# A change to a kernel

A Trainium2 kernel in Tile. Each change is traced through the code before it is run; then its result is given, and at the end why.

## The inputs

From the reference program:

~~~python
D_MODEL = 1024
BATCH = 1
SEQ = 1024
DEPTH = 2
PLE_DIM = 256
HEAD_DIM = 64
DA_HEADS = 4
DA_V = 2 * HEAD_DIM
DA_QK = DA_HEADS * 2 * HEAD_DIM
DA_WIDTH = DA_HEADS * DA_V
MLA_HEADS = 8
MLA_NOPE = 64
MLA_ROPE = 32
MLA_V = 64
MLA_Q_RANK = 256
MLA_KV_RANK = 128
MLA_WIDTH = MLA_HEADS * MLA_V
SW_HEADS = 8
SW_KV_HEADS = 2
SW_GROUP = SW_HEADS // SW_KV_HEADS
SW_WINDOW = 128
SW_WIDTH = SW_HEADS * HEAD_DIM
N_BRANCHES = 3
REL_BUCKETS = 32
REL_MAX_DIST = 128
BIAS_HEADS = DA_HEADS + SW_HEADS
Q_BLOCK = 128
ROPE_THETA = 10000.0
EPS = 1e-6
NEG = -1e30
IN_SIZES = (DA_QK, DA_QK, DA_WIDTH, DA_WIDTH,
            MLA_Q_RANK, MLA_KV_RANK, MLA_ROPE, MLA_WIDTH,
            SW_HEADS * HEAD_DIM, SW_KV_HEADS * HEAD_DIM, SW_KV_HEADS * HEAD_DIM, SW_WIDTH,
            N_BRANCHES * D_MODEL)
IN_TOTAL = sum(IN_SIZES)
kernel_name = "hybrid_diffattn_mla_swa_gated_merge"
_drawn_inputs = setup_inputs
def setup_inputs(seed: int = 0) -> dict:
    key = jax.random.key(seed)
    ks = jax.random.split(key, 24)
    f32 = jnp.float32
    def nrm(k, shape, scale):
        return jax.random.normal(k, shape, f32) * scale
    def gain(k, shape):
        return 1.0 + 0.05 * jax.random.normal(k, shape, f32)
    start = jax.random.randint(ks[2], (BATCH, 1), 0, 4096, dtype=jnp.int32)
    positions = start + jnp.arange(SEQ, dtype=jnp.int32)[None, :]
    return {
        "x": nrm(ks[0], (BATCH, SEQ, D_MODEL), 1.0),
        "p": nrm(ks[1], (DEPTH, BATCH, SEQ, PLE_DIM), 1.0),
        "positions": positions,
        "rel_bias": nrm(ks[3], (REL_BUCKETS, BIAS_HEADS), 0.3),
        "norm_pre": gain(ks[4], (DEPTH, D_MODEL)),
        "norm_post": gain(ks[5], (DEPTH, D_MODEL)),
        "w_in": nrm(ks[6], (DEPTH, D_MODEL, IN_TOTAL), D_MODEL ** -0.5),
        "da_lambda": nrm(ks[7], (DEPTH, 4, HEAD_DIM), 0.1),
        "da_subln": gain(ks[8], (DEPTH, DA_V)),
        "mla_q_norm": gain(ks[9], (DEPTH, MLA_Q_RANK)),
        "mla_w_qb": nrm(ks[10], (DEPTH, MLA_Q_RANK, MLA_HEADS * (MLA_NOPE + MLA_ROPE)), MLA_Q_RANK ** -0.5),
        "mla_kv_norm": gain(ks[11], (DEPTH, MLA_KV_RANK)),
        "mla_w_kvb": nrm(ks[12], (DEPTH, MLA_KV_RANK, MLA_HEADS * (MLA_NOPE + MLA_V)), MLA_KV_RANK ** -0.5),
        "sw_sinks": nrm(ks[13], (DEPTH, SW_HEADS), 0.5),
        "w_br_a": nrm(ks[14], (DEPTH, DA_WIDTH, D_MODEL), DA_WIDTH ** -0.5),
        "w_br_b": nrm(ks[15], (DEPTH, MLA_WIDTH, D_MODEL), MLA_WIDTH ** -0.5),
        "w_br_c": nrm(ks[16], (DEPTH, SW_WIDTH, D_MODEL), SW_WIDTH ** -0.5),
        "w_out": nrm(ks[17], (DEPTH, D_MODEL, D_MODEL), D_MODEL ** -0.5),
        "w_ple_gate": nrm(ks[18], (DEPTH, D_MODEL, D_MODEL), D_MODEL ** -0.5),
        "w_ple_proj": nrm(ks[19], (DEPTH, PLE_DIM, D_MODEL), PLE_DIM ** -0.5),
    }
def setup_inputs(seed=0):
    import zlib
    import numpy as np
    out = dict(_drawn_inputs(seed))
    spreads = {}
    factors = {'mla_q_norm': 6.614, 'mla_kv_norm': 3.902, 'sw_sinks': 8.0}
    for name, (base, spread) in spreads.items():
        noise = np.random.default_rng([zlib.crc32(name.encode()), seed]).standard_normal(out[name].shape)
        drawn = base * np.exp(spread * noise) if base else spread * noise
        out[name] = __import__('jax').numpy.asarray(drawn.astype(out[name].dtype))
    for name, factor in factors.items():
        out[name] = (out[name] * factor).astype(out[name].dtype)
    return out
~~~

## The kernel

This version passes the check below. Parts that the changes do not touch are left out, as marked.

~~~python
import math
from contextlib import ExitStack
import numpy as np
import concourse.bacc as _bacc
import concourse.bass as bass
import concourse.tile as tile
from concourse import mybir
from concourse.bass_utils import run_bass_kernel_spmd
F32 = mybir.dt.float32
F32R = mybir.dt.float32r
I32 = mybir.dt.int32
AF = mybir.ActivationFunctionType
ALU = mybir.AluOpType
AX = mybir.AxisListType
P = 128
S = 1024
D = 1024
DEPTH = 2
KT = D // P
PLE = 256
NEG = -1e30
EPS = 1e-6
FILL = (3, 2, 2, 1, 1, 5, 3)
BANKS = dict(mm=3, av=1, sc=2, tr=2)
OFF = dict(aq=0, ak=512, av=1024, az=1536, bq=2048, bkv=2304, bkr=2432, bz=2464,
           cq=2976, ck=3488, cv=3616, cz=3744, g=4256)
ROPE_INV = (
# ... lines 28 to 31 left out
TWO_PI = (6.283203125, -1.7762184143066406e-05, -5.5631971918046474e-08, -4.298538521657624e-12)
POW20_MOD = (0.3369140625, -8.803496893960983e-05)
PI_BELOW = 3.1415925
MLA_SCALE = 96.0 ** -0.5
def t5_bucket(n):
    if n < 16:
        return n
    return min(16 + int(math.log(n / 16) / math.log(8.0) * 16), 31)
def consts_main():
    c = np.zeros((P, 260), np.float32)
    c[:, 0:128] = np.eye(P, dtype=np.float32)
    q, j = np.arange(P)[:, None], np.arange(P)[None, :]
    c[:, 128:256] = np.where(j > q, np.float32(NEG), np.float32(0.0))
    for p in range(P):
        c[p, 256] = np.float32(ROPE_INV[p % 16])
    return c
class Builder:
    def __init__(self, tc, ctx, io):
        self.tc, self.nc, self.ctx, self.io = tc, tc.nc, ctx, io
        self.n = 0
    def uid(self, s):
        self.n += 1
        return f"{s}_{self.n}"
    def pool(self, name, ctx=None, **kw):
        kw.setdefault("bufs", 1)
        return (ctx or self.ctx).enter_context(self.tc.tile_pool(name=self.uid(name), **kw))
    def copy(self, eng, out, in_, scale=None):
        nc = self.nc
        if eng == "a":
# ... lines 61 to 64 left out
        else:
# ... lines 66 to 68 left out
            else:
                e.tensor_scalar(out, in_, scale, None, ALU.mult)
    def split(self, H, L, src, he="a", le="v", scale=None):
        nc = self.nc
        self.copy(he, H, src, scale)
        h = H.bitcast(F32)
        if scale is None:
            (nc.vector if le == "v" else nc.gpsimd).tensor_tensor(L, src, h, ALU.subtract)
        else:
            nc.vector.scalar_tensor_tensor(L, src, scale, h, ALU.mult, ALU.subtract)
    def keep(self, ins):
        return self.tc.keep_in_program_order(ins)
    def mm(self, ps, terms):
        n = len(terms)
        for i, (w, x) in enumerate(terms):
            self.nc.tensor.matmul(ps, w, x, start=i == 0, stop=i == n - 1)
    def setup(self):
# ... lines 86 to 92 left out
        self.ones = cp.tile([P, P], F32, name="ones")
        nc.vector.memset(self.ones, 1.0)
        self.eps = cp.tile([P, 1], F32, name="eps")
        nc.vector.memset(self.eps, EPS)
        nc.scalar.activation(pe.tile([P, 1], F32, name="root"), self.eps, AF.Sqrt)
        self.x0 = [pe.tile([P, D], F32, tag="x", bufs=8, name=self.uid("x")) for _ in range(8)]
        self.pe = pe
        cm = cp.tile([P, 260], F32, name="cm")
        pre = [cp.tile([P, 8], F32, name=f"pre{l}") for l in range(DEPTH)]
        self.pi = cp.tile([P, P], I32, name="pi")
        self.tb = pe.tile([P, 32, 12], F32, name="tb")
        self.W0 = []
        def load_x(t):
            nc.sync.dma_start(self.x0[t], io["x"][0, t * P:(t + 1) * P, :])
# ... lines 107 to 124 left out
        self.ps = self.pool("psum", space=bass.MemoryType.PSUM)
        self.dr = self.pool("dram", space=bass.MemoryType.DRAM)
        self.xT_d = self.dr.tile([D, S], F32, name="xT_d")
        self.o_d = {(l, b): self.dr.tile([512, S], F32, name=f"o_d{l}{b}")
                    for l in range(DEPTH) for b in "abc"}
        self.g_d = self.dr.tile([3 * D, S], F32, name="g_d")
        self.z_d = {(l, b): self.dr.tile([512, S], F32, name=f"z_d{l}{b}")
                    for l in range(DEPTH) for b in "abc"}
        self.bias_d = self.dr.tile([P, 12 * 384], F32, name="bias_d")
        self.rope_d = self.dr.tile([3, 16, S], F32, name="rope_d")
        self.r_d = {(l, b): self.dr.tile([n, S], F32, name=f"r_d{l}{b}")
                    for l in range(DEPTH) for b, n in (("a", 4), ("b", 8), ("c", 8))}
        self.vecs = [{"pre": pre[l]} for l in range(DEPTH)]
    def setup_vecs(self):
        nc, io, cp = self.nc, self.io, self.cp
        for l in range(DEPTH):
# ... lines 141 to 144 left out
            for nm, src, k in (("subln", io["da_subln"][l], 1), ("qn", io["mla_q_norm"][l], 2),
                               ("kvn", io["mla_kv_norm"][l], 1), ("post", io["norm_post"][l], 8)):
                t = cp.tile([P, k], F32, name=f"{nm}{l}")
# ... lines 148 to 150 left out
    def setup_lambda(self, tp):
        nc, io = self.nc, self.io
        for l in range(DEPTH):
            lm = tp.tile([P, 4, 64], F32, tag="lm", name=f"lm{l}")
# ... lines 155 to 157 left out
            pr = tp.tile([P, 2, 64], F32, tag="pr", name=f"pr{l}")
            lv = lm.rearrange("p (a b) d -> p a b d", b=2)
            nc.gpsimd.tensor_tensor(pr, lv[:, :, 0, :], lv[:, :, 1, :], ALU.mult)
            sm = tp.tile([P, 2], F32, tag="sm", name=f"sm{l}")
# ... lines 162 to 164 left out
            nlam = self.cp.tile([P, 1], F32, name=f"nlam{l}")
# ... lines 166 to 168 left out
            sub = self.cp.tile([P, 1], F32, name=f"sub{l}")
            nc.gpsimd.tensor_scalar(sub, self.vecs[l]["subln"], 1.0 - lam_init, None, ALU.mult)
            self.vecs[l]["sub"] = sub
    def setup_bias(self, tp):
# ... lines 173 to 176 left out
        G = tp.tile([P, 12, 384], F32, name="G")
# ... lines 178 to 186 left out
    def setup_trig(self, tp):
        nc, pi = self.nc, self.pi
        ang, v, k, d1, d0, a1 = (tp.tile([P, P], F32, name=n) for n in
                                 ("ang", "vv", "kk", "d1", "d0", "a1"))
        V = nc.vector
        def rnd(out, in_, step):
            m = 1.5 * 2.0 ** 23 * step
            V.tensor_scalar(out, in_, m, None, ALU.add)
            V.tensor_scalar(out, out, m, None, ALU.subtract)
        def fold(x, dc):
            for d, c in dc:
                V.scalar_tensor_tensor(x, d, -TWO_PI[c], x, ALU.mult, ALU.add)
# ... lines 199 to 218 left out
        tr = tp.tile([P, 3, P], F32, name="trig")
        sn = tp.tile([P, 2, P], F32, name="sincos")
# ... lines 221 to 226 left out
        self.cosT = self.cp.tile([P, 8, 2, 16], F32, name="cosT")
        self.sinT = self.cp.tile([P, 8, 2, 16], F32, name="sinT")
# ... lines 229 to 240 left out
    def load_raw(self, src, pool=None, bufs=2, tag="w"):
        kt, n = src.shape[0] // P, src.shape[1]
        raw = (pool or self.w).tile([P, kt, n], F32, tag=tag + "r", bufs=bufs, name=self.uid("wr"))
        self.nc.sync.dma_start(raw, src.rearrange("(k p) n -> p k n", p=P))
        return raw
    def load_w(self, src, arr=None, le="v", pool=None, bufs=2, tag="w"):
        pool = pool or self.w
        kt, n = src.shape[0] // P, src.shape[1]
        raw = self.W0.pop(0) if self.W0 else self.load_raw(src, pool, bufs, tag)
        if arr is not None:
            return arr(raw)
        H = pool.tile([P, kt, n], F32R, tag=tag + "H", bufs=bufs, name=self.uid("wH"))
        L = pool.tile([P, kt, n], F32R, tag=tag + "L", bufs=bufs, name=self.uid("wL"))
        with self.tc.high_priority():
            self.split(H, L, raw, he="a", le=le)
        return H, L
    def psum(self, tag):
        return self.ps.tile([P, 512], F32, tag=tag, bufs=BANKS[tag],
                            name=self.uid(tag))
    def group(self, ps, kts, stat, mov):
        terms = []
        for kt in range(kts):
            sH, sL = stat(kt)
            mH, mL = mov(kt)
            terms += [(sH, mH), (sH, mL), (sL, mH)]
        n = len(terms)
        for i, (w, x) in enumerate(terms):
            self.nc.tensor.matmul(ps, w, x, start=i == 0, stop=i == n - 1)
            if i % 6 == 5:
                yield
    def unit(self, W, kts, rhs, evac, c0=0, halves=(0, 1), m=P, tag="mm"):
        H, L = W
        for hf in halves:
            ps = self.psum(tag)
            yield from self.group(ps[:m], kts, lambda kt: (H[:, kt, c0:c0 + m], L[:, kt, c0:c0 + m]),
                                  lambda kt: rhs[hf][kt])
            with self.tc.high_priority():
                evac(hf, ps)
            yield
    def big_tiles(self):
        return [[tuple(self.big.tile([P, 512], F32R, tag="big", bufs=32, name=self.uid("big"))
                       for _ in range(2)) for kt in range(KT)] for hf in range(2)]
    def win(self, l, c, n=P):
        return self.io["w_in"][l][:, c:c + n]
    def later(self, *gens, front=False):
        gens = list(gens)
        if front:
            i = 1 if self.fillers and self.fillers[0] is self.started else 0
            self.fillers[i:i] = gens
        else:
            self.fillers += gens
        return gens
    def fill(self, n):
        while n > 0 and self.fillers:
            self.started = self.fillers[0]
            try:
                next(self.fillers[0])
                n -= 1
            except StopIteration:
                self.fillers.pop(0)
    def drain(self, *gens):
        if self.fillers and self.fillers[0] is self.started and self.started not in gens:
            gens = (self.started, *gens)
        for g in gens:
            for _ in g:
                pass
            if g in self.fillers:
                self.fillers.remove(g)
    @staticmethod
    def by_halves(*units):
        for hf in range(2):
            for u in units:
                for _ in range(5):
                    next(u)
        for u in units:
            next(u, None)
    def weave(self, gen, n):
        for _ in gen:
            self.fill(n)
    def sq_add(self, pool, st, src, eng="g"):
        nc = self.nc
        if st is None:
            acc = pool.tile([P, 512], F32, tag="acc", bufs=2, name=self.uid("acc"))
            nc.scalar.activation(acc, src, AF.Square)
            return acc
        sq = pool.tile([P, 512], F32, tag="sq", bufs=2, name=self.uid("sq"))
        nc.scalar.activation(sq, src, AF.Square)
        (nc.gpsimd if eng == "g" else nc.vector).tensor_tensor(st, st, sq, ALU.add)
        return st
    def rstd(self, pool, acc, n):
        nc = self.nc
        ps = self.psum("tr")
        for t in range(4):
            self.nc.tensor.matmul(ps[:, t:t + 1], acc[:, t * P:(t + 1) * P], self.ones[:, 0:1],
                             start=True, stop=True)
        st = pool.tile([P, 4], F32, tag="rs", bufs=2, name=self.uid("rs"))
        nc.scalar.activation(st, ps[:, 0:4], AF.Sqrt, bias=self.eps, scale=1.0 / n)
        nc.vector.reciprocal(st, st)
        dg = pool.tile([P, 4, P], F32, tag="dg", bufs=1, name=self.uid("dg"))
        rs = self.psum("tr")
        for t in range(4):
            nc.vector.tensor_scalar(dg[:, t], self.ident, st[:, t:t + 1], None, ALU.mult)
        for t in range(4):
            self.nc.tensor.matmul(rs[:, t * P:(t + 1) * P], self.ones, dg[:, t], start=True, stop=True)
        return rs
    def norm_split(self, pool, x, w, rs, H, L, he="a", le="v"):
        nc = self.nc
        m = pool.tile([P, 512], F32, tag="m", bufs=2, name=self.uid("m"))
        nc.vector.scalar_tensor_tensor(m, x, w, rs, ALU.mult, ALU.mult)
        self.split(H, L, m, he, le)
    def entry(self):
        nc = self.nc
        w = self.vecs[0]["pre"]
        self.hT = self.big_tiles()
        pl = self.pe
        for hf in range(2):
            xs = self.x0[hf * 4:hf * 4 + 4]
            for x in xs:
                sq = pl.tile([P, D], F32, tag="xsq", bufs=1, name=self.uid("xsq"))
                st = pl.tile([P, 2], F32, tag="xst", bufs=4, name=self.uid("xst"))
                nc.scalar.activation(sq, x, AF.Square, accum_out=st[:, 0:1])
                nc.scalar.activation(st[:, 0:1], st[:, 0:1], AF.Sqrt, bias=self.eps, scale=1.0 / D)
                nc.vector.reciprocal(st[:, 1:2], st[:, 0:1])
                nc.vector.tensor_scalar(x, x, st[:, 1:2], None, ALU.mult)
            for kt in range(KT):
                ps = self.psum("sc" if kt % 2 else "tr")
                for t in range(4):
                    self.nc.tensor.transpose(ps[:, t * P:(t + 1) * P], xs[t][:, kt * P:(kt + 1) * P],
                                        self.ident)
                H, L = self.hT[hf][kt]
                wk = w[:, kt:kt + 1]
                nc.scalar.activation(H, ps, AF.Copy, scale=wk)
                nc.vector.scalar_tensor_tensor(L, ps, wk, H.bitcast(F32), ALU.mult, ALU.subtract)
    def z_unit(self, l, b, j):
        W = self.load_w(self.win(l, OFF[b + "z"] + j * P))
        def evac(hf, ps):
            st = self.zp.tile([P, 512], F32, tag="zs", bufs=2, name=self.uid("zs"))
            self.copy("a", st, ps)
            self.nc.sync.dma_start(
                self.z_d[l, b][j * P:(j + 1) * P, hf * 512:(hf + 1) * 512], st)
        yield from self.unit(W, KT, self.hT, evac)
    def g_unit(self, l, bi, j):
        W = self.load_w(self.win(l, OFF["g"] + bi * D + j * P))
        def evac(hf, ps):
            st = self.zp.tile([P, 512], F32, tag="zs", bufs=2, name=self.uid("zs"))
            self.copy("a", st, ps)
            r0 = bi * D + j * P
            self.nc.sync.dma_start(self.g_d[r0:r0 + P, hf * 512:(hf + 1) * 512], st)
        yield from self.unit(W, KT, self.hT, evac)
    def stack_q(self, pool, l, c, tiles):
        W = self.load_w(self.win(l, c))
        def evac(hf, ps):
            sl = slice(hf * 512, hf * 512 + 512)
            for m in range(2):
                self.split(tiles[m][0:64, sl], tiles[m][64:128, sl], ps[m * 64:m * 64 + 64], scale=0.125)
        yield from self.unit(W, KT, self.hT, evac)
    def stack_k(self, pool, l, c, tiles, swapped):
        W = self.load_w(self.win(l, c))
        def evac(hf, ps):
            sl = slice(hf * 512, hf * 512 + 512)
            for m in range(2):
                self.split(tiles[m][0:64, sl], tiles[m][64:128, sl], ps[m * 64:m * 64 + 64])
                self.nc.sync.dma_start(swapped[m][0:64, sl].bitcast(F32), tiles[m][64:128, sl].bitcast(F32))
                self.nc.sync.dma_start(swapped[m][64:128, sl].bitcast(F32), tiles[m][0:64, sl].bitcast(F32))
        yield from self.unit(W, KT, self.hT, evac)
    def v_unit(self, pool, l, c, put):
        W = self.load_w(self.win(l, c))
        def evac(hf, ps):
            vT = pool.tile([P, 512], F32, tag="vT", bufs=1, name=self.uid("vT"))
            self.copy("a", vT, ps)
            tr = self.psum("tr")
            for t in range(4):
                self.nc.tensor.transpose(tr[:, t * P:(t + 1) * P], vT[:, t * P:(t + 1) * P], self.ident)
            put(hf, tr.rearrange("p (t d) -> p t d", t=4))
        yield from self.unit(W, KT, self.hT, evac)
    def put_rows(self, pool, l, b, R):
        n = R.shape[1]
        tr = self.psum("tr")
        self.nc.tensor.transpose(tr[:n, 0:P], R, self.ident)
        rt = self.zp.tile([n, P], F32, tag="rt", name=self.uid("rt"))
        self.nc.vector.tensor_copy(rt, tr[:n, 0:P])
        self.nc.sync.dma_start(self.r_d[l, b].rearrange("h (i p) -> (h i) p", p=P), rt)
    def wt_tiles(self, pool, bufs=2):
        return tuple(pool.tile([P, 512], F32R, tag=t, bufs=bufs, name=self.uid(t)) for t in ("wtH", "wtL"))
    def diag_tiles(self, pool):
        self.diag = [tuple(pool.tile([P, 512], F32R, name=self.uid("wd")) for _ in range(2))
                     for _ in range(2)]
        for t in self.diag:
            for x in t:
                self.nc.gpsimd.memset(x[:, 0:P].bitcast(F32), 0.0)
    def sw(self, l):
        nc = self.nc
        with ExitStack() as ctx:
            pl = self.pool("sw", ctx)
            sink = pl.tile([P, 8], F32, name=self.uid("sink"))
            nc.gpsimd.dma_start(sink, self.io["sw_sinks"][l:l + 1, :].to_broadcast([P, 8]))
            bias = pl.tile([P, 8, 256], F32, name=self.uid("swb"))
            nc.gpsimd.dma_start(bias, self.bias_ap(4, 8))
            pe = self.pool("swe", ctx, side="right")
            kA = [pe.tile([P, S], F32R, name=self.uid("kA")) for _ in range(2)]
            qs = [pe.tile([P, S], F32R, name=self.uid("q")) for _ in range(2)]
            kB = [pl.tile([P, S], F32R, name=self.uid("kB")) for _ in range(2)]
            qs += [pl.tile([P, S], F32R, name=self.uid("q")) for _ in range(6)]
            Vp = pl.tile([P, 2, 2, 4, P], F32R, name=self.uid("Vp"))
            self.sums = pl.tile([P, 8, 8], F32, name=self.uid("sums"))
            R = pl.tile([P, 8, 8], F32, name=self.uid("R"))
            def put(hf, tr):
                for g in range(2):
                    self.split(Vp[:, g, hf, :, 0:64], Vp[:, g, hf, :, 64:128],
                               tr[:, :, g * 64:(g + 1) * 64])
            self.by_halves(self.stack_k(pl, l, OFF["ck"], kA, kB),
                           self.stack_q(pl, l, OFF["cq"], qs[0:2]))
            self.drain(self.stack_q(pl, l, OFF["cq"] + P, qs[2:4]))
            self.drain(self.v_unit(pl, l, OFF["cv"], put))
            rest = self.later(self.stack_q(pl, l, OFF["cq"] + 2 * P, qs[4:6]),
                              self.stack_q(pl, l, OFF["cq"] + 3 * P, qs[6:8]), front=True)
            late = None
            for g in range(2):
                if g == 1:
                    self.drain(*rest)
                    if not l:
                        self.setup_vecs()
                        self.setup_lambda(pl)
                        self.setup_trig(pl)
                for i in range(8):
                    t = self.sw_tile(l, pl, g, i, bias, sink, qs, kA[g], kB[g], Vp)
                    next(t)
                    self.fill(FILL[0])
                    if late:
                        next(late, None)
                    late = t
            self.fill(FILL[0])
            next(late, None)
            nc.vector.reciprocal(R, self.sums)
            self.put_rows(pl, l, "c", R.rearrange("p h i -> p (h i)"))
            self.fill(FILL[5])
    def sw_tile(self, l, pl, g, i, bias, sink, qs, kA, kB, Vp):
        nc = self.nc
        v = self.vecs[l]
        k0 = 0 if i else P
        w = 256 - k0
        nk = w // P
        pss, mx = [], pl.tile([P, 4], F32, tag="mx", bufs=4, name=self.uid("mx"))
        for c in range(2):
            ps = self.psum("sc").rearrange("p (h k) -> p h k", h=2)
            for hh in range(2):
                q = qs[g * 4 + c * 2 + hh][:, i * P:(i + 1) * P]
                sl = slice((i - 1) * P + k0, (i + 1) * P)
                self.mm(ps[:, hh, k0:], [(q, kA[:, sl]), (q, kB[:, sl])])
            h0 = g * 4 + c * 2
            nc.vector.tensor_tensor(ps[:, :, k0:], ps[:, :, k0:], bias[:, h0:h0 + 2, k0:], ALU.add)
            nc.vector.tensor_reduce(mx[:, 2 * c:2 * c + 2], ps[:, :, k0:], AX.X, ALU.max)
            pss.append(ps)
        sk = sink[:, g * 4:g * 4 + 4]
        st = pl.tile([P, 3, 4], F32, tag="st", bufs=4, name=self.uid("st"))
        nm, sm, es = st[:, 0], st[:, 1], st[:, 2]
        nc.vector.tensor_tensor(mx, mx, sk, ALU.max)
        nc.vector.tensor_scalar(nm, mx, -1.0, None, ALU.mult)
        nc.vector.tensor_tensor(es, sk, mx, ALU.subtract)
        nc.scalar.activation(es, es, AF.Exp)
        e = pl.tile([P, 4, 256], F32, tag="e", bufs=3, name=self.uid("e"))
        for h in range(4):
            nc.scalar.activation(e[:, h, k0:], pss[h // 2][:, h % 2, k0:], AF.Exp,
                                 bias=nm[:, h:h + 1], accum_out=sm[:, h:h + 1])
        nc.vector.tensor_tensor(self.sums[:, g * 4:g * 4 + 4, i], sm, es, ALU.add)
        yield
        terms = []
        for kk in range(nk):
            tr = self.psum("tr")
            for h in range(4):
                self.nc.tensor.transpose(tr[:, h * P:(h + 1) * P], e[:, h, k0 + kk * P:k0 + (kk + 1) * P],
                                    self.ident)
            H, L = self.wt_tiles(pl, 3)
            self.split(H, L, tr)
            t = i - nk + 1 + kk
            vp = Vp[:, g, t // 4, t % 4, :]
            terms += [(vp, H), (vp, L)]
        av = self.psum("sc" if i % 2 else "av")
        self.mm(av, terms)
        o = self.fold_halves(pl, av, 512)
        nc.sync.dma_start(
            self.o_d[l, "c"][g * 256:(g + 1) * 256, i * P:(i + 1) * P].rearrange("(h d) q -> d h q", d=64),
            o.rearrange("p (h q) -> p h q", h=4))
    def fold_halves(self, pl, av, n):
        lo = self.zp.tile([64, n], F32, tag="o", bufs=2, name=self.uid("lo"))
        self.copy("a", lo, av[64:128, :n])
        self.nc.vector.tensor_tensor(lo, av[0:64, :n], lo, ALU.add)
        return lo
    def bias_ap(self, h0, n):
        b = self.bias_d
        return bass.AP(tensor=b.tensor, offset=b.offset + h0 * 384 + 127,
                       ap=[[12 * 384 - 1, P], [384, n], [1, 256]])
    @staticmethod
    def chunks(n):
        if n <= 512:
            return [(0, n)]
        a = max(n - 512, 256)
        return [(0, a), (a, n - a)]
    def rows(self, pl, n, terms, near, sums):
        nc = self.nc
        ch = self.chunks(n)
        st = pl.tile([P, 2], F32, tag="st", bufs=8, name=self.uid("st"))
        pss = []
        for c, (k0, w) in enumerate(ch):
            ps = self.psum("sc")
            self.mm(ps[:, :w], [(q, k[:, k0:k0 + w]) for q, k in terms])
            near(ps, k0, w)
            nc.vector.tensor_reduce(st[:, c:c + 1], ps[:, :w], AX.X, ALU.max, negate=len(ch) == 1)
            pss.append(ps)
        if len(ch) == 2:
            nc.vector.tensor_reduce(st[:, 0:1], st[:, 0:2], AX.X, ALU.max, negate=True)
        e = pl.tile([P, S], F32, tag="e", bufs=4, name=self.uid("e"))
        for c, (k0, w) in enumerate(ch):
            nc.scalar.activation(e[:, k0:k0 + w], pss[c][:, :w], AF.Exp, bias=st[:, 0:1],
                                 accum_out=sums[:, c:c + 1])
        return e
    def weighted(self, pl, ws, b, vterms):
        nc = self.nc
        terms = []
        av = self.av = self.psum("av")
        self.square_sums(av)
        def add(last):
            for i, (w, x) in enumerate(terms):
                self.nc.tensor.matmul(av[:, 0:256], w, x, start=self.first and not i,
                            stop=last and i == len(terms) - 1)
            self.first = self.first and not terms
            terms.clear()
        self.first = True
        for kp in range(b + 1):
            tr = self.psum("tr")
            if kp == b:
                self.diag.reverse()
            H, L = self.diag[0] if kp == b else self.wt_tiles(pl)
            for a in range(2):
                kt = 2 * kp + 1 - a
                for q in range(2):
                    if kt <= 2 * b + q:
                        self.nc.tensor.transpose(tr[:, (2 * a + q) * P:(2 * a + q + 1) * P],
                                       ws[q][:, kt * P:(kt + 1) * P], self.ident)
            z = P if kp == b else 0
            self.split(H[:, z:], L[:, z:], tr[:, z:])
            add(False)
            for a in (1, 0):
                kt = 2 * kp + 1 - a
                terms += vterms(kt, H[:, a * 256:(a + 1) * 256], L[:, a * 256:(a + 1) * 256])
            yield
        add(True)
    def square_sums(self, ps):
        if self.squares:
            sq, ms = self.squares
            for q in range(2):
                self.nc.tensor.matmul(ps[:, 256 + q:257 + q], sq[:, q * P:(q + 1) * P],
                                      self.ones[:, 0:1], start=True, stop=True)
            self.nc.vector.tensor_copy(ms, ps[:, 256:258])
            self.squares = None
    def da(self, l):
        nc = self.nc
        v = self.vecs[l]
        with ExitStack() as ctx:
            pl = self.pool("da", ctx)
            bias = pl.tile([P, 4, 256], F32, name=self.uid("dab"))
            nc.sync.dma_start(bias, self.bias_ap(0, 4))
            heads = []
            self.diag_tiles(pl)
            s0 = pl.tile([P, 4, 8], F32, name=self.uid("s0"))
            ms = pl.tile([P, 4, 8], F32, name=self.uid("ms"))
            self.s0, self.ms = s0, ms
            def prep(h):
                t = {}
                for nm in ("q", "kA", "kB"):
                    t[nm] = [pl.tile([P, S], F32R, tag=f"{nm}{m}", bufs=2, name=self.uid(nm))
                             for m in range(2)]
                for nm in ("VH", "VL"):
                    t[nm] = pl.tile([P, 8, P], F32R, tag=nm, bufs=2, name=self.uid(nm))
                def put(hf, tr):
                    sl = slice(hf * 4, hf * 4 + 4)
                    self.split(t["VH"][:, sl], t["VL"][:, sl], tr)
                heads.append(t)
                return (self.stack_k(pl, l, OFF["ak"] + h * P, t["kA"], t["kB"]),
                        self.stack_q(pl, l, OFF["aq"] + h * P, t["q"]),
                        self.v_unit(pl, l, OFF["av"] + h * P, put))
            for g in prep(0):
                self.weave(g, 1)
            late = iter(())
            for h in range(4):
                nxt = []
                for b in range(4):
                    late = self.da_block(l, pl, h, b, heads[h], bias, late)
                    if not b and h < 3:
                        nxt = self.later(*prep(h + 1), front=True)
                self.drain(*nxt)
            self.weave(late, FILL[1])
            self.square_sums(self.psum("av"))
            f = lambda t: t.rearrange("p h i -> p (h i)")
            s0, ms = f(s0), f(ms)
            nc.vector.reciprocal(s0, s0)
            nc.vector.tensor_tensor(ms, ms, s0, ALU.mult)
            nc.vector.tensor_tensor(ms, ms, s0, ALU.mult)
            nc.scalar.activation(ms, ms, AF.Sqrt, bias=self.eps, scale=1.0 / P)
            nc.vector.reciprocal(ms, ms)
            nc.vector.tensor_tensor(ms, ms, s0, ALU.mult)
            self.put_rows(pl, l, "a", ms)
            self.fill(FILL[6])
    def da_block(self, l, pl, h, b, t, bias, late):
        nc = self.nc
        nlam = self.vecs[l]["nlam"]
        ws = []
        for i in (2 * b, 2 * b + 1):
            n = (i + 1) * P
            es = []
            def near(ps, k0, w):
                a = max(n - 256, k0)
                if a < k0 + w:
                    nc.vector.tensor_tensor(ps[:, a - k0:w], ps[:, a - k0:w],
                                            bias[:, h, a - n + 256:k0 + w - n + 256], ALU.add)
            sm = pl.tile([P, 6], F32, tag="sm", bufs=4, name=self.uid("sm"))
            for m in range(2):
                q = t["q"][m][:, i * P:(i + 1) * P]
                es.append(self.rows(pl, n, [(q, t["kA"][m]), (q, t["kB"][m])], near,
                                    sm[:, 2 * m:2 * m + 2]))
                if not m:
                    next(late, None)
                    self.fill(FILL[2])
            e0, e1 = es
            s0 = self.s0[:, h, i:i + 1]
            if n > 512:
                nc.vector.tensor_tensor(s0, sm[:, 0:1], sm[:, 1:2], ALU.add)
                nc.vector.tensor_tensor(sm[:, 2:3], sm[:, 2:3], sm[:, 3:4], ALU.add)
            else:
                nc.gpsimd.tensor_copy(s0, sm[:, 0:1])
            nc.vector.reciprocal(sm[:, 4:5], sm[:, 2:3])
            nc.vector.scalar_tensor_tensor(sm[:, 5:6], sm[:, 4:5], nlam, s0, ALU.mult, ALU.mult)
            nc.vector.scalar_tensor_tensor(
                e0[:, :n], e1[:, :n], sm[:, 5:6], e0[:, :n], ALU.mult, ALU.add)
            ws.append(e0)
            next(late, None)
            self.fill(FILL[1])
        self.weave(late, FILL[2])
        def vterms(kt, H, L):
            return [(t["VH"][:, kt], H), (t["VH"][:, kt], L), (t["VL"][:, kt], H)]
        def rest():
            yield from self.weighted(pl, ws, b, vterms)
            o = self.zp.tile([P, 256], F32, tag="o", bufs=2, name=self.uid("o"))
            av = self.av
            self.copy("a", o, av[:, :256])
            sq = pl.tile([P, 256], F32, tag="sq", bufs=2, name=self.uid("sq"))
            nc.scalar.activation(sq, av[:, :256], AF.Square)
            self.squares = sq, self.ms[:, h, 2 * b:2 * b + 2]
            nc.sync.dma_start(self.o_d[l, "a"][h * P:(h + 1) * P, b * 256:(b + 1) * 256], o)
        return rest()
    def mla(self, l):
        nc, io = self.nc, self.io
        v = self.vecs[l]
        with ExitStack() as ctx:
            pl = self.pool("mla", ctx)
            kH = [pl.tile([P, S], F32R, name=self.uid("kH")) for _ in range(2)]
            kL = [pl.tile([P, S], F32R, name=self.uid("kL")) for _ in range(2)]
            cq = [[tuple(pl.tile([P, 512], F32R, name=self.uid("cq")) for _ in range(2))
                   for _ in range(2)] for _ in range(2)]
            ckv = [[tuple(pl.tile([P, 512], F32R, name=self.uid("ckv")) for _ in range(2))]
                   for _ in range(2)]
            tq = pl.tile([P, S], F32, name=self.uid("tq"))
            nc.gpsimd.memset(tq[0:64], MLA_SCALE)
            for c, r0 in ((2, 64), (2, 80), (0, 96), (1, 112)):
                nc.sync.dma_start(tq[r0:r0 + 16], self.rope_d[c])
            pq = pl
            with ExitStack() as c2:
                self.mla_entry(l, self.pool("mlan", c2), kH, kL, cq, ckv)
            pl = self.pool("mlah", ctx)
            self.diag_tiles(pl)
            heads = {}
            sums = pl.tile([P, 8, 8, 2], F32, name=self.uid("sums"))
            nc.gpsimd.memset(sums, 0.0)
            self.sums = sums
            def prep(h):
                def arr(raw):
                    H = self.w.tile([P, 2, P], F32R, tag="wH", bufs=2, name=self.uid("wH"))
                    L = self.w.tile([P, 2, P], F32R, tag="wL", bufs=2, name=self.uid("wL"))
                    with self.tc.high_priority():
                        for d0, s0, n in ((0, 0, 96), (96, 80, 16), (112, 64, 16)):
                            self.split(H[:, :, d0:d0 + n], L[:, :, d0:d0 + n], raw[:, :, s0:s0 + n])
                    return H, L
                W = self.load_w(io["mla_w_qb"][l][:, h * 96:(h + 1) * 96], arr)
                qH, qL = (pq.tile([P, S], F32R, tag=t, bufs=2, name=self.uid(t)) for t in ("qH", "qL"))
                def evac_q(hf, ps):
                    sl = slice(hf * 512, hf * 512 + 512)
                    m = pq.tile([P, 512], F32, tag="m", bufs=1, name=self.uid("m"))
                    nc.vector.tensor_tensor(m, ps, tq[:, sl], ALU.mult)
                    self.split(qH[:, sl], qL[:, sl], m)
                yield from self.unit(W, 2, cq, evac_q)
                heads.setdefault(h, {})["q"] = qH, qL
            def prep_kv(h):
                u = h % 2
                vp = pl.tile([P, 8, P], F32R, tag="vp", bufs=2, name=self.uid("vp"))
                def evac_kv(hf, ps):
                    sl = slice(hf * 512, hf * 512 + 512)
                    vT = pl.tile([P, 512], F32, tag="vT", name=self.uid("vT"))
                    self.copy("a", vT, ps)
                    self.split(kH[u][0:64, sl], kL[u][0:64, sl], vT[0:64], le="g")
                    tr = self.psum("tr")
                    for t in range(4):
                        self.nc.tensor.transpose(tr[:, t * 64:(t + 1) * 64], vT[64:128, t * P:(t + 1) * P],
                                            self.ident[64:128, 64:128])
                    t4 = slice(hf * 4, hf * 4 + 4)
                    self.split(vp[:, t4, 0:64], vp[:, t4, 64:128],
                               tr[:, 0:256].rearrange("p (t d) -> p t d", t=4))
                W = self.load_w(io["mla_w_kvb"][l][:, h * P:(h + 1) * P])
                yield from self.unit(W, 1, ckv, evac_kv)
                heads.setdefault(h, {}).update(k=(kH[u], kL[u]), vp=vp)
            self.weave(prep(0), 2)
            self.weave(prep_kv(0), 2)
            late = iter(())
            for h in range(8):
                nxt = []
                for b in range(4):
                    late = self.mla_block(l, pl, h, b, late=late, **heads[h])
                    if b == 1 and h < 7:
                        nxt += self.later(prep(h + 1), front=True)
                    if b == 2 and h < 7:
                        nxt += self.later(prep_kv(h + 1), front=True)
                self.drain(*nxt)
            self.weave(late, FILL[3])
            R = pl.tile([P, 8, 8], F32, name=self.uid("R"))
            nc.vector.tensor_tensor(R, sums[:, :, :, 0], sums[:, :, :, 1], ALU.add)
            nc.vector.reciprocal(R, R)
            self.put_rows(pl, l, "b", R.rearrange("p h i -> p (h i)"))
    def mla_entry(self, l, p2, kH, kL, cq, ckv):
        nc = self.nc
        v = self.vecs[l]
        N = 416
        WH = p2.tile([P, KT, N], F32R, name=self.uid("WH"))
        WL = p2.tile([P, KT, N], F32R, name=self.uid("WL"))
        for c in range(4):
            sl = slice(2 * c, 2 * c + 2)
            raw = self.w.tile([P, 2, N], F32, tag="wr", bufs=2, name=self.uid("wr"))
# ... lines 776 to 779 left out
        for hf in range(2):
            raws = []
            st = p2.tile([P, 2, 4], F32, tag="st", bufs=2, name=self.uid("st"))
            for t in range(4):
# ... lines 784 to 788 left out
                r = p2.tile([P, 512], F32, tag="raw", bufs=5, name=self.uid("raw"))
                nc.vector.tensor_copy(r[:, :N], ps[:, :N])
                sq = p2.tile([P, 256], F32, tag="sq", bufs=2, name=self.uid("sq"))
# ... lines 792 to 795 left out
                rot = p2.tile([P, 2, 32], F32, tag="rot", bufs=2, name=self.uid("rot"))
# ... lines 797 to 810 left out
            for j in range(4):
# ... lines 812 to 814 left out
                if j < 3:
                    H, L = cq[hf][j] if j < 2 else ckv[hf][0]
# ... lines 817 to 819 left out
                else:
                    sl = slice(hf * 512, hf * 512 + 512)
                    for u in range(2):
                        self.split(kH[u][64:128, sl], kL[u][64:128, sl], tr[64:128])
    def mla_block(self, l, pl, h, b, q, k, vp, late):
        nc = self.nc
        ws = []
        for i in (2 * b, 2 * b + 1):
            n = (i + 1) * P
            def near(ps, k0, w):
                if k0 + w == n:
                    nc.vector.tensor_tensor(ps[:, w - P:w], ps[:, w - P:w], self.cmask, ALU.add)
# ... lines 832 to 837 left out
        def vterms(kt, H, L):
            return [(vp[:, kt], H), (vp[:, kt], L)]
        def rest():
            yield from self.weighted(pl, ws, b, vterms)
            o = self.fold_halves(pl, self.av, 256)
            nc.sync.dma_start(self.o_d[l, "b"][h * 64:(h + 1) * 64, b * 256:(b + 1) * 256], o)
        return rest()
    def merge(self, l):
        nc, io = self.nc, self.io
        v = self.vecs[l]
        with ExitStack() as ctx:
            pl = self.pool("merge", ctx)
            y = [[pl.tile([P, 512], F32, name=self.uid("y")) for _ in range(KT)] for _ in range(2)]
            while self.fillers:
                self.drain(self.fillers[0])
            for bi, b in enumerate("abc"):
                if b == "b":
                    og = [[tuple(self.big.tile([P, 512], F32R, tag="big", bufs=32, name=self.uid("og"))
                                 for _ in range(2)) for _ in range(4)] for _ in range(2)]
                else:
                    og = [[tuple(pl.tile([P, 512], F32R, tag=t, bufs=8, name=self.uid(t))
# ... lines 859 to 864 left out
                for j in range(KT):
                    if j % 2 == 0:
                        W = self.load_w(io["w_br_" + b][l][:, j * P:(j + 2) * P])
                    r0 = bi * D + j * P
                    s = pl.tile([P, S], F32, tag="sig", bufs=4, name=self.uid("sig"))
                    nc.sync.dma_start(s, self.g_d[r0:r0 + P, :])
                    nc.scalar.activation(s, s, AF.Sigmoid)
                    def evac(hf, ps):
                        yy, sh = y[hf][j], s[:, hf * 512:(hf + 1) * 512]
                        if b == "a":
                            nc.vector.tensor_tensor(yy, ps, sh, ALU.mult)
                            return
                        nc.vector.tensor_tensor(sh, ps, sh, ALU.mult)
                        if b == "b":
                            nc.gpsimd.tensor_tensor(yy, sh, yy, ALU.add)
                        else:
                            nc.vector.tensor_tensor(yy, sh, yy, ALU.add)
                            self.split(*self.yT[hf][j], yy)
# ... lines 883 to 885 left out
    def gated(self, l, pl, b, hf, j, out):
        nc = self.nc
        src = (slice(j * P, (j + 1) * P), slice(hf * 512, (hf + 1) * 512))
        o = pl.tile([P, 512], F32, tag="o", bufs=3, name=self.uid("o"))
        z = pl.tile([P, 512], F32, tag="z", bufs=3, name=self.uid("z"))
        nc.sync.dma_start(o, self.o_d[l, b][src])
        nc.sync.dma_start(z, self.z_d[l, b][src])
        rb = pl.tile([P, 512], F32, tag="rb", bufs=3, name=self.uid("rb"))
# ... lines 894 to 898 left out
        sg = pl.tile([P, 512], F32, tag="sg", bufs=3, name=self.uid("sg"))
# ... lines 900 to 907 left out
    def tail(self, l):
        nc, io = self.nc, self.io
        v = self.vecs[l]
        with ExitStack() as ctx:
            pl = self.pool("tail", ctx)
            pT = [[tuple(pl.tile([P, 512], F32R, name=self.uid("pT")) for _ in range(2))
                   for _ in range(2)] for _ in range(2)]
            def load_p(hf):
                pt = pl.tile([P, 4, PLE], F32, tag="pt", name=self.uid("pt"))
                nc.sync.dma_start(
                    pt, io["p"][l, 0, hf * 512:(hf + 1) * 512, :].rearrange("(t p) d -> p t d", p=P))
                for kt in range(2):
                    tr = self.psum("tr")
                    for t in range(4):
                        self.nc.tensor.transpose(tr[:, t * P:(t + 1) * P], pt[:, t, kt * P:(kt + 1) * P],
                                            self.ident)
                    self.split(*pT[hf][kt], tr)
            xn = [[pl.tile([P, 512], F32, name=self.uid("xn")) for _ in range(KT)] for _ in range(2)]
# ... lines 926 to 928 left out
            for hf in range(2):
                acc, xs = None, []
                if not l:
                    for t in range(4):
                        x = px.tile([P, D], F32, tag="x", bufs=4, name=self.uid("x"))
# ... lines 934 to 936 left out
                for j in range(KT):
                    W = self.load_w(io["w_out"][l][:, j * P:(j + 1) * P], le="v")
                    def evac(h_, ps):
                        nonlocal acc
                        nc.vector.tensor_copy(xn[hf][j], ps)
                        acc = self.sq_add(pl, acc, ps, "v" if j == KT - 1 else "g")
# ... lines 943 to 946 left out
                for j in range(KT):
                    x = xn[hf][j]
                    if l:
                        xo = px.tile([P, 512], F32, tag="xo", bufs=3, name=self.uid("xo"))
# ... lines 951 to 965 left out
            def put_out(hf, j):
                for t in range(4):
                    tr = self.psum("tr")
                    for kk in range(4):
                        self.nc.tensor.transpose(tr[:, kk * P:(kk + 1) * P],
                                       xn[hf][j + kk][:, t * P:(t + 1) * P], self.ident)
                    ot = pl.tile([P, 512], F32, tag="ot", bufs=4, name=self.uid("ot"))
                    self.copy("av"[t % 2], ot, tr)
                    r0 = hf * 512 + t * P
                    nc.sync.dma_start(io["out"][r0:r0 + P, j * P:(j + 4) * P], ot)
                    yield
            for hf in range(2):
                acc = None
                for j in range(KT):
                    if j % 4 == 0:
                        Wp = self.load_w(io["w_ple_proj"][l][:, j * P:(j + 4) * P], pool=pl, tag="p", bufs=1)
                    W = self.load_w(io["w_ple_gate"][l][:, j * P:(j + 1) * P], le="v")
                    x = xn[hf][j]
                    sg = pl.tile([P, 512], F32, tag="sg", bufs=2, name=self.uid("sg"))
                    def evac_p(h_, ps):
                        self.pp = ps
                    def evac_g(h_, ps):
                        nc.scalar.activation(sg, ps, AF.Sigmoid)
# ... lines 989 to 1025 left out
def program(tc, **io):
    with ExitStack() as ctx:
        Builder(tc, ctx, io).build()
NAMES = ("x", "p", "positions", "rel_bias", "norm_pre", "norm_post", "w_in", "da_lambda", "da_subln",
         "mla_q_norm", "mla_w_qb", "mla_kv_norm", "mla_w_kvb", "sw_sinks", "w_br_a", "w_br_b", "w_br_c",
         "w_out", "w_ple_gate", "w_ple_proj")
def kernel(**inputs):
    arrays = {n: np.ascontiguousarray(np.asarray(inputs[n])) for n in NAMES}
    arrays["cm"] = consts_main()
    nc = _bacc.Bacc("TRN2", target_bir_lowering=False, num_devices=1)
    io = {n: nc.dram_tensor(n, a.shape, mybir.dt.from_np(a.dtype), kind="ExternalInput").ap()
          for n, a in arrays.items()}
    io["out"] = nc.dram_tensor("out_0_dram", (S, D), F32, kind="ExternalOutput").ap()
    with tile.TileContext(nc) as tc:
        program(tc, **io)
    r = run_bass_kernel_spmd(nc, [arrays], core_ids=[0])
    return r.results[0]["out_0_dram"].reshape(1, S, D)
~~~

## The check

Each version is built for the chip and then run in the instruction-level simulator with its race detector on. The run must end, and the outputs must be finite and agree with the reference within bounds. A version can fail by a data race, a semaphore race, a deadlock, NaN or inf, wrong values, a read of memory that it has not written, or a refusal by the build. The simulator fills memory that was never written with NaN and refuses most reads of bytes that still belong to an earlier tile. Tile gives a tile its slot at its first write; tiles of one tag take their slots in the order in which the code first writes them, while other ready work may be reordered; a deadlock over slots is found when the kernel is built. The race detector takes semaphore waits and drains, with what follows from them, as order. Queue order serves between TensorE's matmuls and transposes, except in the row-tile case below; on another engine it does not order a compute instruction's write after an earlier compute instruction's read, whatever the distance. It also counts as data races, when nothing orders them, two engines on one PSUM bank and 32-partition quadrant, reads included; two matmuls from different row tiles of one tiling mode into one bank and quadrant; and two Pool instructions in which different Q7 cores both read or both write the same 16 partitions, the cores being counted from each operand's start partition. A wait on an engine's compute instruction covers its earlier compute instructions. Most reads of SBUF or PSUM bytes last written under another tensor's name are refused, padding included.

## Change 1, to the kernel above

~~~diff
--- before.py
+++ after.py
@@ -403,6 +403,23 @@
                 self.nc.sync.dma_start(swapped[m][0:64, sl].bitcast(F32), tiles[m][64:128, sl].bitcast(F32))
                 self.nc.sync.dma_start(swapped[m][64:128, sl].bitcast(F32), tiles[m][0:64, sl].bitcast(F32))
         yield from self.unit(W, KT, self.hT, evac)
+    def rows_q(self, pool, l, c, tiles):
+        W = self.load_w(self.win(l, c))
+        def evac(hf, ps):
+            sl = slice(hf * 512, hf * 512 + 512)
+            for m in range(2):
+                a, b = slice(m * 64, m * 64 + 64), slice(64 - m * 64, 128 - m * 64)
+                self.split(tiles[m][a, sl], tiles[m][b, sl], ps[a], scale=0.125)
+        yield from self.unit(W, KT, self.hT, evac)
+    def rows_k(self, pool, l, c, tiles, low):
+        W = self.load_w(self.win(l, c))
+        def evac(hf, ps):
+            sl = slice(hf * 512, hf * 512 + 512)
+            for m in range(2):
+                a, b = slice(m * 64, m * 64 + 64), slice(64 - m * 64, 128 - m * 64)
+                self.split(tiles[m][a, sl], low[a, sl], ps[a])
+                self.nc.sync.dma_start(tiles[m][b, sl].bitcast(F32), tiles[m][a, sl].bitcast(F32))
+        yield from self.unit(W, KT, self.hT, evac)
     def v_unit(self, pool, l, c, put):
         W = self.load_w(self.win(l, c))
         def evac(hf, ps):
@@ -554,6 +571,44 @@
             nc.scalar.activation(e[:, k0:k0 + w], pss[c][:, :w], AF.Exp, bias=st[:, 0:1],
                                  accum_out=sums[:, c:c + 1])
         return e
+    def two(self, pss, qs, ks, low, at=(0, 1)):
+        nc = self.nc
+        for ps, q, k in zip(pss, qs, ks):
+            nc.tensor.matmul(ps, q, k, start=True, stop=False)
+        for ps, q, m in zip(pss, qs, at):
+            a = slice(m * 64, m * 64 + 64)
+            nc.tensor.matmul(ps, q[a], low[a], start=False, stop=True)
+    def two_rows(self, pl, n, qs, kA, kL, near, sums):
+        nc = self.nc
+        ch = [(0, n)]
+        if n > 512:
+            b = max(n - 512, 256)
+            ch = [(0, n - b), (n - b, b)]
+        w = ch[0][1]
+        pss = [[self.psum("sc")] for _ in range(2)]
+        sts = [pl.tile([P, 2], F32, tag="st", bufs=8, name=self.uid("st")) for _ in range(2)]
+        self.two([p[0][:, :w] for p in pss], qs, [x[:, :w] for x in kA], kL[:, :w])
+        for m in range(2):
+            near(pss[m][0], 0, w)
+            nc.vector.tensor_reduce(sts[m][:, 0:1], pss[m][0][:, :w], AX.X, ALU.max, negate=len(ch) == 1)
+        for m in range(2):
+            st = sts[m]
+            if len(ch) == 2:
+                k0, w1 = ch[1]
+                ps = self.psum("mm")
+                a = slice(m * 64, m * 64 + 64)
+                self.mm(ps[:, :w1], [(qs[m], kA[m][:, k0:n]), (qs[m][a], kL[a, k0:n])])
+                near(ps, k0, w1)
+                nc.vector.tensor_reduce(st[:, 1:2], ps[:, :w1], AX.X, ALU.max)
+                nc.vector.tensor_reduce(st[:, 0:1], st[:, 0:2], AX.X, ALU.max, negate=True)
+                pss[m].append(ps)
+            e = pl.tile([P, S], F32, tag="e", bufs=4, name=self.uid("e"))
+            for c, (k0, w) in enumerate(ch):
+                nc.scalar.activation(e[:, k0:k0 + w], pss[m][c][:, :w], AF.Exp, bias=st[:, 0:1],
+                                     accum_out=sums[m][:, c:c + 1])
+            pss[m], ps, out = None, None, [e]
+            del e
+            yield out.pop()
     def weighted(self, pl, ws, b, vterms):
         nc = self.nc
         terms = []
@@ -607,17 +662,18 @@
             self.s0, self.ms = s0, ms
             def prep(h):
                 t = {}
-                for nm in ("q", "kA", "kB"):
+                for nm in ("q", "kA"):
                     t[nm] = [pl.tile([P, S], F32R, tag=f"{nm}{m}", bufs=2, name=self.uid(nm))
                              for m in range(2)]
+                t["kL"] = pl.tile([P, S], F32R, tag="kL", bufs=2, name=self.uid("kL"))
                 for nm in ("VH", "VL"):
                     t[nm] = pl.tile([P, 8, P], F32R, tag=nm, bufs=2, name=self.uid(nm))
                 def put(hf, tr):
                     sl = slice(hf * 4, hf * 4 + 4)
                     self.split(t["VH"][:, sl], t["VL"][:, sl], tr)
                 heads.append(t)
-                return (self.stack_k(pl, l, OFF["ak"] + h * P, t["kA"], t["kB"]),
-                        self.stack_q(pl, l, OFF["aq"] + h * P, t["q"]),
+                return (self.rows_k(pl, l, OFF["ak"] + h * P, t["kA"], t["kL"]),
+                        self.rows_q(pl, l, OFF["aq"] + h * P, t["q"]),
                         self.v_unit(pl, l, OFF["av"] + h * P, put))
             for g in prep(0):
                 self.weave(g, 1)
@@ -654,13 +710,13 @@
                     nc.vector.tensor_tensor(ps[:, a - k0:w], ps[:, a - k0:w],
                                             bias[:, h, a - n + 256:k0 + w - n + 256], ALU.add)
             sm = pl.tile([P, 6], F32, tag="sm", bufs=4, name=self.uid("sm"))
-            for m in range(2):
-                q = t["q"][m][:, i * P:(i + 1) * P]
-                es.append(self.rows(pl, n, [(q, t["kA"][m]), (q, t["kB"][m])], near,
-                                    sm[:, 2 * m:2 * m + 2]))
-                if not m:
-                    next(late, None)
-                    self.fill(FILL[2])
+            two = self.two_rows(pl, n, [x[:, i * P:(i + 1) * P] for x in t["q"]], t["kA"], t["kL"],
+                                near, [sm[:, 0:2], sm[:, 2:4]])
+            es.append(next(two))
+            next(late, None)
+            self.fill(FILL[2])
+            es.append(next(two))
+            two.close()
             e0, e1 = es
             s0 = self.s0[:, h, i:i + 1]
             if n > 512:
~~~

### Trace

1. Hunks in diff order.
 - `rows_q` and `rows_k` are new. They write F32R tiles `q`, `kA` and `low` from an "mm" PSUM tile, and `rows_k` copies one half of `kA` by DMA.
 - `two` and `two_rows` are new. They hold two "sc" banks, take one "mm" bank per map when n > 512, and use the tags "st" (8) and "e" (4).
 - `prep` drops tags `kB0` and `kB1` and adds tag `kL` (2 bufs, [128, 1024] F32R).
 - `da_block` replaces two `rows` calls by a generator advanced twice, with `next(late, None)` and `self.fill(FILL[2])` still in between.

2. Halves written by `rows_q`. For m=0, a=0:64 and b=64:128. For m=1, a=64:128 and b = slice(64-64, 128-64) = 0:64. `self.split(tiles[m][a, sl], tiles[m][b, sl], ps[a], scale=0.125)` puts qH on a and qL on b. So q0=[qH;qL] and q1=[qL;qH]. Both halves and both column ranges (hf=0,1) are written. ScalarE copies PSUM rows a to SBUF rows a. VectorE takes one PSUM and one SBUF input, both starting at a, and writes to b; `stack_q` also wrote a half at another start partition than its PSUM source. One PSUM tensor input is within the VectorE limit.

3. Halves written by `rows_k`. `self.split(tiles[m][a, sl], low[a, sl], ps[a])` gives kH on a of `kA[m]` and kL on a of the shared `low`. m=0 fills `low` 0:64 and m=1 fills 64:128. The DMA fills `tiles[m][b]` from `tiles[m][a]`, so kA[m]=[kH;kH]. Source and destination are disjoint partitions. The copy bitcasts both sides to F32, so it is no cast, which the Trainium skill would confine to GpSimd's DMA path. The values are already rounded by the ScalarE write. Is any byte of `kA` or `kL` unwritten before a matmul? No: a, b and both `hf` column ranges are covered under the same tile names.

4. Arithmetic of `two`. The first matmul contracts 128 rows: for m=0, qH·kH + qL·kH; for m=1, qL·kH + qH·kH. The second contracts rows a: `q[a]` is qH for both maps and `low[a]` is that map's kL. The total is qH·kH + qL·kH + qH·kL. The old pair also held qL·kL, second order in the rounding remainder. `group` throughout the kernel uses the same three terms, so accuracy stays at its level.

5. PSUM flags. Is either bank's partial sum damaged by the interleaving? Order: start into bank A, start into bank B, accumulate into A, accumulate into B. A and B are separate "sc" tiles, each `[P, 512]` F32, one full bank. The `first_mm` clear reaches only the bank it writes, and each accumulate covers the same columns w as its start. Both sums survive.

6. Row tiles. The low matmuls have K=64, at rows 0 for m=0 and rows 64 for m=1, so they may overlap in the array. The hazard in the Trainium skill's PSUM page is two different row tiles writing one bank and quadrant. Here they go to `pss[0][0]` and `pss[1][0]`, different banks. Inside one bank there is one 128-row matmul and one 64-row matmul, which are not two row tiles of one tiling mode. Can a later tile in a bank meet an older row tile? A slot is reused only after the exponentials read it, and those wait on its matmuls. Both operands start at the same partition (0 or 64), legal row positions. No collision.

7. Chunks.
 - n=128: ch=[(0,128)]; `near` takes a=max(-128,0)=0 and bias 128:256.
 - n=512: one chunk; a=256, bias 0:256.
 - n=640: b=256, chunks (0,384) and (384,256). First chunk: a=384 is not below 384, so no bias. Second: ps 0:256, bias 0:256.
 - n=896: b=384, chunks (0,512) and (512,384). Second: a=640, ps 128:384, bias 0:256.
 - n=1024: (0,512) and (512,512); ps 256:512.
 No width exceeds 512. The last loop rebinds `w`, but m=1 uses `w1` from `ch[1]` and its own loop values, so the rebinding is harmless.

8. Maxima. One chunk: `negate=True` leaves -max in st[:,0:1]. Two chunks: plain maxima in columns 0 and 1, then `st[:, 0:2]` is reduced with `negate=True`. The bias of each `activation` is then right. `accum_out` goes to sm[:,0:2] for m=0 and sm[:,2:4] for m=1, which `da_block` reads as before. Columns 1 and 3 are read only if n > 512, when both were written.

9. "sc" slots. Both banks are taken before the first yield. Does anything run in the gap that wants "sc"? `late` uses "tr" and, through `weighted`, "av". The fillers are `z_unit`/`g_unit` where queued (the queueing lines in build are left out), `rows_k`, `rows_q` and `v_unit`; those printed use "mm" and "tr". The `sw_tile` users of "sc" are not fillers. Bank B waits for nothing that needs a third "sc".

10. "mm" slots, 3. A filler suspended in `unit` may hold one tile with a partial sum. At i=7, m=0 takes a second and releases it after its exponential; the filler moves 2 steps and may evacuate and take another; m=1 takes one. With slots taken from a free pool, the unfinished filler keeps one and the others keep coming free, because the score tile's readers are issued in the same stretch of code. `pss[m], ps, out = None, None, [e]` also drops the Python names before the yield. Could the filler's evacuation depend on the score's exponential, and that on the filler's slot? The exponential needs its matmuls, the bias add, `st`, an "e" slot and an "sm" slot, and not the slot that the filler holds. No cycle.

11. "e" slots, 4. Worst case is b=0 of a new head, where the old `late` has four key pairs. Before e1 of i=1 there are three `next(late)` calls, so two old rows are live with e0 of i=0, e0 of i=1, and a fifth request follows. Does ScalarE block for ever? The fourth pair's transposes sit on TensorE after the m=1 scores; they need a "tr" slot whose earlier reads precede this exponential, and no output of it. They run and the slots free. At b=0 no "mm" score tile exists, and m=1's score matmuls now come earlier still, needing no "e". For b=2 the old block has two pairs and for b=3 three, all issued before the fifth request. This closes without a cycle.

12. Space and small tags. Four 4 KiB `kB` buffers leave and two 4 KiB `kL` buffers arrive, so SBUF shrinks by 8 KiB per partition. "st" holds two live tiles per row block out of 8. `two.close()` runs after the second yield, with all of its instructions already issued.

13. Cross-engine order. VectorE adds the bias on bank A while TensorE may write bank B; these are different banks. Removing `kB` removes its DMA waits, and no reader of `kB` is left in `da`; `sw` keeps its own through `stack_k`.

14. Weighing. No printed line yields a fault. The riskiest new access is the 64-row accumulate at rows 64:128 following a 128-row start in the same bank, beside a rows-0:64 matmul. It is closed by `pss = [[self.psum("sc")] for _ in range(2)]`, which gives each row tile its own bank. Second is the added "mm" user among suspended fillers, closed by the release of each score tile within its own stretch. The forecast is that the version passes.

Verdict before the run: it passes the check (chance of passing: 83 in 100).

### Result

The version passed the check. It also gave the right result on a Trainium2 chip.

## Why change 1 passed

A near version deadlocked:

~~~text
DeadlockException: Deadlock detected!
Tile sc_477_2638 (needed by I-2639, InstMatmult from kernel.py::84) is waiting for a slot of tag 'sc' of pool 'psum_15' (bufs=2); all of that tag's slots are held by sc_473_2628, sc_474_2629.
Tile vT_537_2991 (needed by I-2992, InstTensorCopy from kernel.py::62) is waiting for a slot of tag 'vT' of pool 'da_370' (bufs=1); all of that tag's slots are held by vT_534_2957.
Tile kA_574_3163 (needed by I-3271, InstTensorCopy from kernel.py::62) is waiting for a slot of tag 'kA0' of pool 'da_370' (bufs=2); all of that tag's slots are held by kA_380_2022, kA_444_2506.
[cut]
~~~

From that version to this one:

~~~diff
--- before.py
+++ after.py
@@ -596,5 +596,5 @@
             if len(ch) == 2:
                 k0, w1 = ch[1]
-                ps = self.psum("sc")
+                ps = self.psum("mm")
                 a = slice(m * 64, m * 64 + 64)
                 self.mm(ps[:, :w1], [(qs[m], kA[m][:, k0:n]), (qs[m][a], kL[a, k0:n])])
@@ -607,5 +607,7 @@
                 nc.scalar.activation(e[:, k0:k0 + w], pss[m][c][:, :w], AF.Exp, bias=st[:, 0:1],
                                      accum_out=sums[m][:, c:c + 1])
-            yield e
+            pss[m], ps, out = None, None, [e]
+            del e
+            yield out.pop()
     def weighted(self, pl, ws, b, vterms):
         nc = self.nc
@@ -715,4 +717,5 @@
             self.fill(FILL[2])
             es.append(next(two))
+            two.close()
             e0, e1 = es
             s0 = self.s0[:, h, i:i + 1]
~~~

The place most easily broken is the third score bank of a query row block. `two_rows` takes `pss = [[self.psum("sc")] for _ in range(2)]`, which is both "sc" slots (`BANKS` gives `sc=2`). For n > 512 it then needs one more bank for map 0's second chunk. Neither first bank can be given up yet. Map 0's is read by an exponential whose bias `st[:, 0:1]` is the maximum over both chunks. Map 1's exponential comes later and needs its own second chunk.

`ps = self.psum("mm")` keeps this right: the second chunk draws on the three "mm" slots. The near version had `self.psum("sc")` there, and its build reports `sc_477` waiting while `sc_473` and `sc_474` hold both slots. The name counter fits: two banks (473, 474), two `sts` tiles (475, 476), then the second-chunk bank (477). The vT and kA0 waits in the message are likely consequences.

The old `rows` handled one map at a time, so its two chunks fitted in two "sc" slots. The rule comes from the code's slot counts and the message. The near version was stopped at the build, so it has no chip result.

The trace in hindsight. The forecast was right. Steps 9 and 10 decided it: "Both banks are taken before the first yield", and the second chunk's "mm" bank is released after its exponential. What the trace left unsaid is why a third "sc" request would be fatal: the maximum over both chunks pins both first banks. Step 14 ranked the 64-row accumulate first and the "mm" user only second. The recounts hold: `FILL[2]` is 2, three `next(late)` calls precede the fifth "e" request, and SBUF shrinks by 8 KiB. The pass settles the slot doubts of steps 10 and 11 for the build. For the row tiles of step 6, the simulator and the chip run both came out right. Step 9 noted that the queueing lines in build are left out.

To carry over. When a change interleaves two computations that each hold a PSUM bank until a reduction over all their chunks, count the banks of each tag held before the first release, including the second chunk's, against that tag's slots.
